# A change to a kernel

A Trainium2 kernel in Tile. Each change is traced through the code before it is run; then its result is given, and at the end why.

## The inputs

From the reference program:

~~~python
D_MODEL = 1024
BATCH = 1
SEQ = 512
DEPTH = 2
N_A_LAYERS = DEPTH // 2
N_B_LAYERS = DEPTH - N_A_LAYERS
EPS = 1e-6
EXPAND = 2
CONV_D = EXPAND * D_MODEL
CONV_WIDTH = 3
N_HEADS = 16
HEAD_DIM = D_MODEL // N_HEADS
N_KV_GROUPS = 4
HEADS_PER_GROUP = N_HEADS // N_KV_GROUPS
ATTN_D = N_HEADS * HEAD_DIM
KV_D = N_KV_GROUPS * HEAD_DIM
N_BRANCH = 3
N_KV_STREAMS = 6
ROT_DIM = HEAD_DIM // 4
ROPE_THETA = 500000.0
CMP_BLOCK = 32
CMP_STRIDE = 16
CMP_R = CMP_BLOCK // CMP_STRIDE
CMP_HIDDEN = 4 * HEAD_DIM
SLC_BLOCK = 64
SLC_RATIO = SLC_BLOCK // CMP_STRIDE
N_SELECT = 16
N_LOCAL = 2
WINDOW = 512
Q_BLOCK = 64
FORCE_SCORE = 1e4
kernel_name = "yoco_shortconv_nsa_hybrid"
_drawn_inputs = setup_inputs
def setup_inputs(seed: int = 0) -> dict:
    key = jax.random.key(seed)
    ks = jax.random.split(key, 20)
    f = jnp.float32
    nrm = lambda k, shape, s: jax.random.normal(k, shape, f) * s
    gain = lambda k, shape: 1.0 + 0.01 * jax.random.normal(k, shape, f)
    b_in_cols = ATTN_D + N_HEADS * N_BRANCH + ATTN_D
    return {
        "x": jax.random.normal(ks[0], (BATCH, SEQ, D_MODEL), f),
        "a_norm": gain(ks[1], (N_A_LAYERS, D_MODEL)),
        "a_w_in": nrm(ks[2], (N_A_LAYERS, D_MODEL, 4 * CONV_D), D_MODEL ** -0.5),
        "a_conv_w": nrm(ks[3], (N_A_LAYERS, CONV_WIDTH, CONV_D), CONV_WIDTH ** -0.5),
        "a_w_out": nrm(ks[4], (N_A_LAYERS, CONV_D, D_MODEL), CONV_D ** -0.5),
        "kv_norm": gain(ks[5], (D_MODEL,)),
        "w_kv": nrm(ks[6], (D_MODEL, N_KV_STREAMS * KV_D), D_MODEL ** -0.5),
        "cmp_pos_k": nrm(ks[7], (CMP_BLOCK, HEAD_DIM), 0.1),
        "cmp_w1_k": nrm(ks[8], (CMP_BLOCK * HEAD_DIM, CMP_HIDDEN), (CMP_BLOCK * HEAD_DIM) ** -0.5),
        "cmp_w2_k": nrm(ks[9], (CMP_HIDDEN, HEAD_DIM), CMP_HIDDEN ** -0.5),
        "cmp_pos_v": nrm(ks[10], (CMP_BLOCK, HEAD_DIM), 0.1),
        "cmp_w1_v": nrm(ks[11], (CMP_BLOCK * HEAD_DIM, CMP_HIDDEN), (CMP_BLOCK * HEAD_DIM) ** -0.5),
        "cmp_w2_v": nrm(ks[12], (CMP_HIDDEN, HEAD_DIM), CMP_HIDDEN ** -0.5),
        "b_norm": gain(ks[13], (N_B_LAYERS, D_MODEL)),
        "b_w_in": nrm(ks[14], (N_B_LAYERS, D_MODEL, b_in_cols), D_MODEL ** -0.5),
        "b_w_out": nrm(ks[15], (N_B_LAYERS, ATTN_D, D_MODEL), ATTN_D ** -0.5),
        "final_norm": gain(ks[16], (D_MODEL,)),
    }
def setup_inputs(seed=0):
    import zlib
    import numpy as np
    out = dict(_drawn_inputs(seed))
    spreads = {}
    factors = {'a_norm': 5.101,
     'kv_norm': 64.0,
     'cmp_pos_k': 46.581,
     'cmp_pos_v': 82.17,
     'b_norm': 64.0,
     'final_norm': 187.011}
    for name, (base, spread) in spreads.items():
        noise = np.random.default_rng([zlib.crc32(name.encode()), seed]).standard_normal(out[name].shape)
        drawn = base * np.exp(spread * noise) if base else spread * noise
        out[name] = __import__('jax').numpy.asarray(drawn.astype(out[name].dtype))
    for name, factor in factors.items():
        out[name] = (out[name] * factor).astype(out[name].dtype)
    return out
~~~

## The kernel

This version passes the check below.

~~~python
from contextlib import ExitStack
import numpy as np
import concourse.bass as bass
import concourse.tile as tile
from concourse import mybir
from concourse._compat import with_exitstack
F32 = mybir.dt.float32
F32R = mybir.dt.float32r
AF = mybir.ActivationFunctionType
OP = mybir.AluOpType
AX = mybir.AxisListType
T, D = 512, 1024
NT, KC = T // 128, D // 128
CD = 2048
NCT = CD // 128
H, G, HD = 16, 4, 64
EPS = 1e-6
BIG = 3e38
C_ID, C_C, C_S, C_CB, C_C1, C_KEEP = 0, 128, 640, 1152, 1280, 1408
C_PM, C_CM, C_END = 1408, 1536, 1664
S_KV, S_B, S_CONV, S_POS = 0, 8, 16, 64
S_A = 96
S_END = 104
NRAW = 3
HP = 30
F0, F1, N0, N1, B0, B1, B2, B3, X0, X1 = -0.011, 0.093, 0.747, 1.016, 0.256, 0.385, 0.175, 1.118, 0.332, -0.006
SC = 3
PB = (2, 3, 1, 2)
ORDER = "kkvvkkakbakvvkvcvbdvcvd"
Q0, Z0, Q1, Z1 = 3, 1, 7, 3
A0, A1 = 5, 46
def f(ap):
    return ap.bitcast(F32)
@with_exitstack
def trunk_kernel(
    ctx: ExitStack,
    tc: tile.TileContext,
    x: bass.AP,
    a_w_in: bass.AP,
    a_w_out: bass.AP,
    w_kv: bass.AP,
    w1k: bass.AP,
    w1v: bass.AP,
    w2k: bass.AP,
    w2v: bass.AP,
    b_w_in: bass.AP,
    b_w_out: bass.AP,
    final_norm: bass.AP,
    small: bass.AP,
    cst: bass.AP,
    out: bass.AP,
):
    nc = tc.nc
    pe, act, dve, pool = nc.tensor, nc.scalar, nc.vector, nc.gpsimd
    PSUM = bass.MemoryType.PSUM
    def sb(name, bufs, side="left", stack=ctx):
        return stack.enter_context(tc.tile_pool(name=name, bufs=bufs, side=side, reuse_waits="tile"))
    def ps(name, stack):
        return stack.enter_context(tc.tile_pool(name=name, bufs=1, space=PSUM, reuse_waits="tile"))
    keep = sb("keep", 1)
    rawp = sb("raw", NRAW)
    wp = sb("w", 3)
    x2 = keep.tile([128, NT, D], F32, name="x2")
    hh = keep.tile([128, KC, T], F32R, name="hh")
    hl = keep.tile([128, KC, T], F32R, name="hl")
    cs = keep.tile([128, C_KEEP], F32, name="cs")
    sm = keep.tile([128, S_END], F32, name="sm")
    eps = keep.tile([128, 1], F32, name="eps")
    stat = keep.tile([128, 16], F32, name="stat")
    causal = keep.tile([128, T], F32, name="causal")
    perm = keep.tile([128, 128], F32R, name="perm")
    bq = keep.tile([128, KC], F32, name="bq")
    ident = cs[:, C_ID:C_ID + 128]
    pool.memset(eps, EPS)
    pool.memset(causal[:, :T - 128], 0.0)
    nc.scalar.dma_start(ident, cst[:, C_ID:C_ID + 128])
    act.activation(stat[:, 15:16], eps, AF.Sqrt)
    def row_units(w, c0, a=KC, b=128, r0=0):
        return w[r0:r0 + a * 128, c0:c0 + b].rearrange("(a p) b -> p a b", p=128)
    class Stream:
        def __init__(self):
            self.units, self.tiles, self.raws, self.at, self.ld = [], [], [], 0, 0
            self.after = None
        def add(self, src, a, b, gain=None, pool_=None, tag="w", lo=None, parts=1):
            self.units.append((src, a, b, gain, pool_, tag, lo or dve, parts))
        def add_ready(self, src, a, b):
            self.units.append((src, a, b))
        def load(self, upto):
            while self.ld < min(upto, len(self.units)):
                src, a, b = self.units[self.ld][:3]
                if len(self.units[self.ld]) == 3:
                    self.raws.append(None)
                    self.ld += 1
                    continue
                w = a // (2 if self.units[self.ld][7] > 1 else 1)
                r = rawp.tile([128, a, b], F32, name="raw", padded_shape=[128, a, 1024 // a])
                for i in range(0, a, w):
                    self.last = nc.sync.dma_start(r[:, i:i + w], src[:, i:i + w])
                self.raws.append(r)
                self.ld += 1
        def split(self, upto):
            while self.at < min(upto, len(self.units)):
                self.load(self.at + 1)
                if len(self.units[self.at]) == 3:
                    src, a, b = self.units[self.at]
                    h = wp.tile([128, a, b], F32R, name="wh")
                    l = wp.tile([128, a, b], F32R, name="wl")
                    for i, x_ in enumerate((h, l)):
                        nc.sync.dma_start(f(x_), src[:, i].rearrange("p (a b) -> p a b", a=a))
                    self.tiles.append((h, l))
                    self.at += 1
                    continue
                src, a, b, gain, p_, tag, lo, parts = self.units[self.at]
                r = self.raws[self.at]
                q = p_ or wp
                h = q.tile([128, a, b], F32R, name=tag + "h")
                l = q.tile([128, a, b], F32R, name=tag + "l")
                w = a // parts
                for i in range(parts):
                    c = slice(i * w, i * w + w)
                    if gain is not None:
                        with tc.issue_after(self.after):
                            pool.tensor_mul(r[:, c], r[:, c], gain[:, c, None].to_broadcast([128, w, b]))
                    act.activation(h[:, c], r[:, c], AF.Copy)
                    lo.tensor_sub(l[:, c], r[:, c], f(h[:, c]))
                self.tiles.append((h, l))
                self.at += 1
        def split_in_parts(self):
            _, a, b, _, _, _, _, parts = self.units[self.at]
            r = self.raws[self.at]
            h = wp.tile([128, a, b], F32R, name="wh")
            l = wp.tile([128, a, b], F32R, name="wl")
            self.tiles.append((h, l))
            self.at += 1
            w = a // parts
            def part(i):
                c = slice(i * w, i * w + w)
                pin(dve.tensor_copy(h[:, c], r[:, c]))
                pin(pool.tensor_sub(l[:, c], r[:, c], f(h[:, c])))
            return part
        def get(self, i, ahead=2):
            self.load(i + ahead + NRAW)
            self.split(i + 1 + ahead)
            return self.tiles[i]
    pin = tc.keep_in_program_order
    def mm3(o, terms, pin=lambda ins: ins):
        n = 3 * len(terms)
        i = 0
        for (ah, al), (bh, bl) in terms:
            for a, b in ((ah, bh), (ah, bl), (al, bh)):
                pin(pe.matmul(o, lhsT=a, rhs=b, start=(i == 0), stop=(i == n - 1)))
                i += 1
    def proj(psum, w):
        wh, wl = w
        mm3(psum, [((wh[:, k, :], wl[:, k, :]), (hh[:, k, :], hl[:, k, :])) for k in range(KC)])
    def rstd(t):
        act.activation(stat[:, 4 + t:5 + t], stat[:, t:t + 1], AF.Sqrt, bias=eps, scale=1.0 / D)
        dve.reciprocal(stat[:, 8 + t:9 + t], stat[:, 4 + t:5 + t])
        return stat[:, 8 + t:9 + t]
    def to_columns(xn, t, psum):
        for half in range(2):
            p = psum.tile([128, 4, 128], F32, name="mm")
            for k in range(4):
                pe.transpose(p[:, k, :], xn[:, (half * 4 + k) * 128:(half * 4 + k + 1) * 128], ident)
            dst = (slice(None), slice(half * 4, half * 4 + 4), slice(t * 128, (t + 1) * 128))
            act.activation(hh[dst], p, AF.Copy)
            dve.tensor_sub(hl[dst], p, f(hh[dst]))
    ws = Stream()
    kd = ctx.enter_context(tc.tile_pool(name="kd", bufs=1, space=bass.MemoryType.DRAM))
    k_dram = kd.tile([2, 2, G * HD, T], F32, name="k_dram")
    NB = 6 * G
    wd = kd.tile([NB, 128, 2, 1024], F32, name="w_dram")
    ready = {}
    class Ahead:
        def __init__(self):
            self.units, self.slots, self.at, self.out = [], {}, 0, 0
        def add(self, key, src, a, b, gain=None):
            ready[key] = (wd[len(self.units)], a, b)
            self.units.append((src, a, b, gain))
        def load(self, n):
            if n < len(self.units):
                src, a, b, _ = self.units[n]
                r = vwp.tile([128, 2, a, b], F32, name=("vh0", "vl0", "vh1", "vl1")[n % 4])
                with tc.issue_after(ws.last.ins):
                    nc.sync.dma_start(r[:, 1], src)
                self.slots[n] = r
        def tick(self):
            n = self.at
            if n == 0:
                self.load(0)
                self.load(1)
            self.load(n + 2)
            if n < len(self.units):
                _, a, b, gain = self.units[n]
                r = self.slots[n]
                if gain is not None:
                    pool.tensor_mul(r[:, 1], r[:, 1], gain[:, :, None].to_broadcast([128, a, b]))
                act.activation(r[:, 0].bitcast(F32R), r[:, 1], AF.Copy)
                dve.tensor_sub(r[:, 1].bitcast(F32R), r[:, 1], r[:, 0])
            if 0 < n <= len(self.units):
                nc.sync.dma_start(wd[n - 1], self.slots.pop(n - 1).rearrange("p s a b -> p s (a b)"))
            self.at += 1
        def upto(self, share):
            while self.at < share * (len(self.units) + 1):
                self.tick()
    vw_stack = ExitStack()
    vwp = sb("vw", 1, "right", vw_stack)
    ps_stack = ExitStack()
    psum = ps_stack.enter_context(tc.tile_pool(name="ps_a", bufs=8, space=PSUM, reuse_waits="tile"))
    a_stack = ExitStack()
    ap_ = sb("a", 2, "right", a_stack)
    wop = sb("wo", 4, "right", a_stack)
    t_stack = ExitStack()
    tp_ = sb("t", 2, "right", t_stack)
    if True:
        index = {}
        order = []
        for i in range(NCT // 2):
            for c in (2 * i, 2 * i + 1):
                for m in (1, 2, 3, 0):
                    order.append(("in", m, c))
            if 0 < i < NCT // 2 - 1:
                order.insert(len(order) - 6, ("out", 2 * i - 2))
                order.insert(len(order) - 6, ("out", 2 * i - 1))
        order += [("out", c) for c in range(NCT - 4, NCT)]
        for o in order:
            index[o] = len(ws.units)
            if o[0] == "in":
                ws.add(row_units(a_w_in, o[1] * CD + o[2] * 128), KC, 128, None, parts=4 if len(ws.units) < 2 else 1)
            else:
                ws.add(a_w_out[o[1] * 128:(o[1] + 1) * 128, :].rearrange("p (a b) -> p a b", a=1), 1, 1024, None, wop, "wo")
        def load_x(t):
            nc.sync.dma_start(x2[:, t, :], x[t * 128:(t + 1) * 128, :])
        nc.scalar.dma_start(sm, small)
        load_x(0)
        load_x(1)
        ws.load(1)
        load_x(2)
        load_x(3)
        ws.load(3)
        for _ in range(4):
            p = psum.tile([128, 512], F32, name="mm")
            pe.matmul(p[:, :T - 128], lhsT=causal[:, :128], rhs=causal[:, :T - 128], start=True, stop=True)
        def norm_tile(t):
            xn = ap_.tile([128, D], F32, name="xn")
            act.activation(xn, x2[:, t, :], AF.Square, accum_out=stat[:, t:t + 1])
            dve.tensor_scalar(xn, x2[:, t, :], rstd(t), None, op0=OP.mult)
            return xn
        early = {}
        def early_half(half, m):
            c = slice(half * 256, half * 256 + 256)
            if half == 0:
                early[m] = psum.tile([128, T], F32, name="mm")
            wh, wl = ws.tiles[index["in", m, 0]]
            mm3(early[m][:, c], [((wh[:, k, :], wl[:, k, :]), (hh[:, k, c], hl[:, k, c])) for k in range(KC)], pin)
        def first_norm(t):
            xn = ap_.tile([128, D], F32, name="xn")
            pin(act.activation(xn, x2[:, t, :], AF.Square, accum_out=stat[:, t:t + 1]))
            pin(act.activation(stat[:, 4 + t:5 + t], stat[:, t:t + 1], AF.Sqrt, bias=eps, scale=1.0 / D))
            pin(dve.reciprocal(stat[:, 8 + t:9 + t], stat[:, 4 + t:5 + t]))
            pin(dve.tensor_scalar(xn, x2[:, t, :], stat[:, 8 + t:9 + t], None, op0=OP.mult))
            return xn
        def to_columns_scaled(xns, half, between=lambda k: None):
            ps_ = [psum.tile([128, 2, 256], F32, name="mm") for _ in range(KC // 2)]
            for i, xn in enumerate(xns):
                for k in range(KC):
                    pin(pe.transpose(ps_[k // 2][:, k % 2, i * 128:(i + 1) * 128], xn[:, k * 128:(k + 1) * 128], ident))
            for k in range(KC):
                between(k)
                p = ps_[k // 2][:, k % 2]
                c = slice(half * 256, half * 256 + 256)
                g = sm[:, S_A + k:S_A + k + 1]
                a = pin(act.activation(hh[:, k, c], p, AF.Copy, scale=g))
                b = pin(dve.scalar_tensor_tensor(hl[:, k, c], p, g, f(hh[:, k, c]), op0=OP.mult, op1=OP.subtract))
            return a, b
        xns = [first_norm(0), first_norm(1)]
        part = ws.split_in_parts()
        to_columns_scaled(xns, 0, lambda k: part(k // 2) if k % 2 == 0 else None)
        early_half(0, 1)
        part = ws.split_in_parts()
        for i in range(4):
            part(i)
        xns = [first_norm(2), first_norm(3)]
        early_half(0, 2)
        last_a, last_d = to_columns_scaled(xns, 1)
        start_stack = ExitStack()
        for ins in (last_a, last_d):
            start_stack.enter_context(tc.issue_after(ins.ins))
        early_half(1, 1)
        early_half(1, 2)
        pm = rawp.tile([128, C_END - C_KEEP], F32, name="raw", padded_shape=[128, 1024])
        nc.scalar.dma_start(pm, cst[:, C_KEEP:])
        act.activation(perm, pm[:, 0:128], AF.Copy)
        dve.tensor_copy(causal[:, T - 128:], pm[:, 128:256])
        pool.tensor_scalar(bq, sm[:, S_B:S_B + KC], -0.125, None, op0=OP.mult)
        nc.sync.dma_start(cs[:, C_C:], cst[:, C_C:C_KEEP])
        ys = {}
        def conv_tile(c):
            w = [sm[:, S_CONV + 3 * c + k:S_CONV + 3 * c + k + 1] for k in range(3)]
            for m in (1, 2, 3, 0):
                if c == 0 and m in early:
                    p = early[m]
                else:
                    p = psum.tile([128, T], F32, name="mm")
                    proj(p, ws.get(index["in", m, c]))
                if m == 1:
                    cc = tp_.tile([128, T], F32, name="cc")
                    act.activation(cc, p, AF.Copy)
                elif m == 2:
                    vp = tp_.tile([128, T + 2], F32, name="vp")
                    pool.memset(vp[:, 0:2], 0.0)
                    dve.tensor_mul(vp[:, 2:], p, cc)
                    cv = tp_.tile([128, T], F32, name="cv")
                    dve.tensor_scalar(cv, vp[:, 0:T], w[0], None, op0=OP.mult)
                    dve.scalar_tensor_tensor(cv, vp[:, 1:T + 1], w[1], cv, op0=OP.mult, op1=OP.add)
                    dve.scalar_tensor_tensor(cv, vp[:, 2:T + 2], w[2], cv, op0=OP.mult, op1=OP.add)
                elif m == 3:
                    sz = tp_.tile([128, T], F32, name="sz")
                    act.activation(sz, p, AF.Silu)
                else:
                    dve.tensor_mul(cv, p, cv)
                    dve.tensor_mul(cv, cv, sz)
                    yh = ap_.tile([128, T], F32R, name="yh", bufs=5)
                    yl = ap_.tile([128, T], F32R, name="yl", bufs=5)
                    act.activation(yh, cv, AF.Copy)
                    dve.tensor_sub(yl, cv, f(yh))
                    ys[c] = (yh, yl)
                yield
        def out_tile(i, t):
            w = [ws.get(index["out", c]) for c in (2 * i, 2 * i + 1)]
            for d in range(2):
                p = psum.tile([128, 512], F32, name="mm")
                terms = []
                for j, c in enumerate((2 * i, 2 * i + 1)):
                    terms.append(tuple((
                        tuple(a[:, t * 128:(t + 1) * 128] for a in ys[c]),
                        tuple(a[:, 0, d * 512:(d + 1) * 512] for a in w[j]),
                    )))
                mm3(p, terms)
                o = x2[:, t, d * 512:(d + 1) * 512]
                dve.tensor_add(o, p, o)
        vw = {}
        def v_unit(s, c0s):
            n = sum(w for _, _, w, _ in c0s)
            h = vwp.tile([128, KC, n], F32R, name=f"vh{s}")
            l = vwp.tile([128, KC, n], F32R, name=f"vl{s}")
            at = 0
            for src, c0, w, gain in c0s:
                r = rawp.tile([128, KC, w], F32, name="raw", padded_shape=[128, KC, 128])
                nc.sync.dma_start(r, row_units(src, c0, KC, w))
                pool.tensor_mul(r, r, gain[:, :, None].to_broadcast([128, KC, w]))
                act.activation(h[:, :, at:at + w], r, AF.Copy)
                dve.tensor_sub(l[:, :, at:at + w], r, f(h[:, :, at:at + w]))
                at += w
            vw[s] = (h, l)
        gkv, gb = sm[:, S_KV:S_KV + KC], sm[:, S_B:S_B + KC]
        ah = Ahead()
        for g in range(G):
            for j in range(2):
                ah.add(("q", g, j), row_units(b_w_in, g * 256 + j * 128), KC, 128, bq)
                ah.add(("z", g, j), row_units(b_w_in, 1072 + g * 256 + j * 128), KC, 128, gb)
                ah.add(("o", g, j), b_w_out[(2 * g + j) * 128:(2 * g + j + 1) * 128, :].rearrange("p (a b) -> p a b", a=1), 1, 1024)
        seen = 0
        for i in range(NCT // 2):
            n = 0
            if i == NCT // 2 - 2:
                v_unit(0, [(w_kv, 768, 128, gkv), (w_kv, 896, 128, gkv)])
                v_unit(1, [(w_kv, 1280, 128, gkv), (w_kv, 1408, 128, gkv), (b_w_in, 1024, 48, gb)])
            for c in (2 * i, 2 * i + 1):
                for _ in conv_tile(c):
                    n += 1
                    seen += 1
                    ah.upto(min(1.0, max(0.0, (seen - A0) / (A1 - A0))))
                    if seen == 4:
                        start_stack.close()
                    if n == 2 and 0 < i < NCT // 2 - 1:
                        for t in range(NT):
                            out_tile(i - 1, t)
    t_stack.close()
    kvp = sb("kv", 1)
    vt = kvp.tile([128, NT, 2, G, 128], F32R, name="vt")
    gates = kvp.tile([128, NT, 48], F32, name="gates")
    bs = Stream()
    bi = {}
    mark = kvp.tile([128, 1], F32, name="mark")
    bs.after = pool.tensor_scalar(mark, f(ys[NCT - 1][1][:, 0:1]), 0.5, None, op0=OP.mult).ins
    def add(key, *a, **k):
        bi[key] = len(bs.units)
        bs.add(*a, **k)
    def add_c(st, j):
        add(("c" + st, j), row_units(w_kv, (0 if st == "k" else 256) + j * 128), KC, 128, gkv)
    def add_w1(st, j):
        add(("w1" + st, j), row_units(w1k if st == "k" else w1v, 0, 4, 256, j * 512), 4, 256)
    def add_rk(s, j):
        add(("rk", s, j), row_units(w_kv, 512 + 512 * s + j * 128), KC, 128, gkv)
    for i, st in enumerate(ORDER):
        n = ORDER[:i].count(st)
        if st in "kv":
            if n in (0, 1):
                add_c(st, n)
            elif n in (3, 4):
                add_w1(st, (n - 3) * 2)
                add_w1(st, (n - 3) * 2 + 1)
        elif n == 0:
            add_rk("abcd".index(st) % 2, "abcd".index(st) // 2)
    def add_b(k, g):
        for j in range(2):
            bi[k, g, j] = len(bs.units)
            bs.add_ready(*ready[k, g, j])
    add_b("q", 0)
    for g in range(G):
        add_b("z", g)
        if g > 0:
            add_b("o", g - 1)
        if g + 1 < G:
            add_b("q", g + 1)
    add_b("o", G - 1)
    def rope(p, psum, nb, tmp, hi, lo, eng=dve):
        sw = psum.tile([128, T], F32, name="mm", bufs=nb)
        pe.matmul(sw, lhsT=perm, rhs=hi, start=True, stop=False)
        pe.matmul(sw, lhsT=perm, rhs=lo, start=False, stop=True)
        t1 = tmp.tile([128, T], F32, name="t1")
        t2 = tmp.tile([128, T], F32, name="t2")
        dve.tensor_mul(t1, p, cs[:, C_C:C_C + T])
        dve.tensor_mul(t2, sw, cs[:, C_S:C_S + T])
        eng.tensor_add(t1, t1, t2)
        return t1
    def v_tile(t):
        ts_ = slice(t * 128, (t + 1) * 128)
        for s in range(2):
            wh, wl = vw[s]
            n = 256 + 48 * s
            p = psum.tile([128, 512], F32, name="mm")
            mm3(p[:, :n], [((hh[:, k, ts_], hl[:, k, ts_]), (wh[:, k, :], wl[:, k, :])) for k in range(KC)])
            pv = p[:, :256].rearrange("p (g d) -> p g d", g=G)
            act.activation(vt[:, t, s, :, 0:HD], pv, AF.Copy)
            dve.tensor_sub(vt[:, t, s, :, HD:], pv, f(vt[:, t, s, :, 0:HD]))
            if s == 1:
                act.activation(gates[:, t, :], p[:, 256:304], AF.Copy)
    last = NCT // 2 - 1
    xns = {}
    for t in range(NT):
        out_tile(last - 1, t)
        out_tile(last, t)
        if t >= 2:
            to_columns(xns[t - 2], t - 2, psum)
        xns[t] = norm_tile(t)
    bs.load(2)
    v_tile(0)
    to_columns(xns[2], 2, psum)
    v_tile(1)
    to_columns(xns[3], 3, psum)
    a_stack.close()
    v_tile(2)
    v_tile(3)
    vw_stack.close()
    kvp2 = sb("kv2", 1)
    kc = kvp2.tile([128, G, 2, 64], F32R, name="kc")
    vc = kvp2.tile([128, 2, G, 128], F32R, name="vc")
    b_stack = ExitStack()
    bp = sb("b", 1, "right", b_stack)
    dve.memset(f(kc), 0.0)
    dve.memset(f(vc), 0.0)
    def compress(st):
        im = bp.tile([128, 16, 128], F32, name="im", bufs=2)
        imv = im.rearrange("p m (g n) -> p m g n", g=G)
        pool.memset(imv[:, :, :, 31:32], 0.0)
        for j in range(2):
            p = psum.tile([128, T], F32, name="mm")
            proj(p, bs.get(bi["c" + st, j]))
            kt = bp.tile([128, 2, T // 2], F32, name="kt", bufs=2)
            halves = p.rearrange("p (u l) -> p l u", l=2)
            for gh in range(2):
                for lp in range(2):
                    act.activation(kt[lp * 64:lp * 64 + 64, gh], halves[gh * 64:gh * 64 + 64, lp], AF.Copy)
            kv_ = kt.rearrange("p g (n m) -> p m g n", m=8)
            for mh in range(2):
                pos0 = S_POS + (0 if st == "k" else 16) + mh * 8
                pos = sm[:, pos0:pos0 + 8, None, None].to_broadcast([128, 8, 2, 31])
                dve.tensor_add(imv[:, mh * 8:mh * 8 + 8, 2 * j:2 * j + 2, 0:31], kv_[:, :, :, mh:mh + 31], pos)
            yield
        imh = bp.tile([128, 16, 128], F32R, name="imh", bufs=2)
        iml = bp.tile([128, 16, 128], F32R, name="iml", bufs=2)
        for q in range(2):
            act.activation(imh[:, 8 * q:8 * q + 8], im[:, 8 * q:8 * q + 8], AF.Copy)
            dve.tensor_sub(iml[:, 8 * q:8 * q + 8], im[:, 8 * q:8 * q + 8], f(imh[:, 8 * q:8 * q + 8]))
        w2r = bp.tile([128, 2, HD], F32, name="w2r")
        nc.scalar.dma_start(w2r, (w2k if st == "k" else w2v).rearrange("(a p) b -> p a b", p=128))
        w2h = bp.tile([128, 2, 2, HD], F32R, name="w2h", bufs=2)
        w2l = bp.tile([128, 2, 2, HD], F32R, name="w2l", bufs=2)
        src = w2r[:, :, None, :].to_broadcast([128, 2, 2, HD])
        act.activation(w2h, src, AF.Copy)
        dve.tensor_sub(w2l, src, f(w2h))
        yield
        p = psum.tile([128, 512], F32, name="mm")
        for j in range(4):
            wh, wl = bs.get(bi["w1" + st, j])
            for m in range(4):
                i0 = 4 * j + m
                for i, (a, b) in enumerate(((imh, wh), (imh, wl), (iml, wh))):
                    pe.matmul(p[:, :256], lhsT=a[:, i0, :], rhs=b[:, m, :], start=(i0 == 0 and i == 0), stop=(i0 == 15 and i == 2))
            if j == 1:
                yield
        hid = bp.tile([128, 256], F32, name="hid")
        act.activation(hid, p[:, :256], AF.Gelu_apprx_tanh)
        yield
        pt = psum.tile([128, 2, 128], F32, name="mm", padded_shape=[128, 4, 128])
        for j in range(2):
            pe.transpose(pt[:, j, :], hid[:, j * 128:(j + 1) * 128], ident)
        hth = bp.tile([128, 2, 128], F32R, name="hth")
        htl = bp.tile([128, 2, 128], F32R, name="htl")
        act.activation(hth, pt, AF.Copy)
        dve.tensor_sub(htl, pt, f(hth))
        if st == "k":
            yield
            p = psum.tile([128, 128], F32, name="mm", padded_shape=[128, 512])
            mm3(p, [((w2h[:, j].rearrange("p r d -> p (r d)"), w2l[:, j].rearrange("p r d -> p (r d)")), (hth[:, j, :], htl[:, j, :])) for j in range(2)])
            pg = p.rearrange("p (g n) -> p g n", g=G)
            for r in range(2):
                rows = slice(64 * r, 64 * r + 64)
                cols = slice(32 * r, 32 * r + 32)
                act.activation(kc[rows, :, 0, cols], pg[rows], AF.Copy)
                dve.tensor_sub(kc[rows, :, 1, cols], pg[rows], f(kc[rows, :, 0, cols]))
        else:
            yield
            p = psum.tile([HD, 128], F32, name="mm", padded_shape=[128, 512])
            mm3(p, [((w2h[:, j, 0, :], w2l[:, j, 0, :]), (hth[:, j, :], htl[:, j, :])) for j in range(2)])
            vT = bp.tile([HD, G, 4, 32], F32, name="vT")
            act.activation(vT, p.rearrange("p (g n) -> p g n", g=G)[:, :, None, :].to_broadcast([HD, G, 4, 32]), AF.Copy)
            yield
            p = psum.tile([128, G, HD], F32, name="mm", padded_shape=[128, 8, HD])
            for g in range(G):
                pe.transpose(p[:, g, :], vT[:, g].rearrange("p r n -> p (r n)"), ident[0:HD, 0:HD])
            for r in range(2):
                rows = slice(64 * r, 64 * r + 64)
                act.activation(vc[rows, r, :, 0:HD], p[rows], AF.Copy)
                dve.tensor_sub(vc[rows, r, :, HD:], p[rows], f(vc[rows, r, :, 0:HD]))
        yield
    def rope_keys(s, j):
        p = psum.tile([128, T], F32, name="mm")
        proj(p, bs.get(bi["rk", s, j]))
        hi = bp.tile([128, T], F32R, name="khi", bufs=2)
        lo = bp.tile([128, T], F32R, name="klo", bufs=2)
        act.activation(hi, p, AF.Copy)
        dve.tensor_sub(lo, p, f(hi))
        yield
        r = rope(p, psum, 8, bp, hi, lo)
        hi = bp.tile([128, T], F32R, name="rhi", bufs=2)
        lo = bp.tile([128, T], F32R, name="rlo", bufs=2)
        act.activation(hi, r, AF.Copy)
        dve.tensor_sub(lo, r, f(hi))
        nc.sync.dma_start(k_dram[s, 0, j * 128:j * 128 + 128], f(hi))
        nc.sync.dma_start(k_dram[s, 1, j * 128:j * 128 + 128], f(lo))
        yield
    gens = {"k": compress("k"), "v": compress("v")}
    for i, st in enumerate("abcd"):
        gens[st] = rope_keys(i % 2, i // 2)
    act.activation(gates, gates, AF.Sigmoid)
    pool.tensor_scalar(gates, gates, 0.5, None, op0=OP.mult)
    for st in ORDER:
        next(gens[st], None)
    b_stack.close()
    ps_stack.close()
    cp = sb("c", 1, "right", ctx)
    psum = ps("ps_c", ctx)
    K = {}
    def load_k(g):
        K[g] = []
        for i, nm in enumerate(("kh", "kl")):
            k = cp.tile([128, 2, T], F32R, name=nm, bufs=2)
            for r in range(2):
                nc.gpsimd.dma_start(k[64 * r:64 * r + 64], k_dram[:, i, g * HD:(g + 1) * HD].rearrange("s p t -> p s t").bitcast(F32R))
            K[g].append(k)
    QS, PC, SZ, Y = {}, {}, {}, {}
    def q_group(g):
        mb, m1 = (cs[:, c:c + 128].rearrange("p (t n) -> p t n", t=NT)[:, :, None, :].to_broadcast([128, NT, w_, 32])
                  for c, w_ in ((C_CB, 2), (C_C1, 4)))
        e = cp.tile([128, T], F32, name="e").rearrange("p (t h n) -> p t h n", t=NT, h=4)
        for j in range(2):
            p = psum.tile([128, T], F32, name="mm", bufs=PB[3])
            wh, wl = bs.get(bi["q", g, j])
            n = 0
            for k in range(KC):
                for a, b in ((wh, hh), (wh, hl), (wl, hh)):
                    pe.matmul(p, lhsT=a[:, k, :], rhs=b[:, k, :], start=(n == 0), stop=(n == 23))
                    n += 1
                if k % 2 == 1:
                    yield
            hi = cp.tile([128, T], F32R, name="qhi")
            lo = cp.tile([128, T], F32R, name="qlo")
            act.activation(hi, p, AF.Copy)
            dve.tensor_sub(lo, p, f(hi))
            yield
            r = rope(p, psum, PB[3], cp, hi, lo, pool if g and j == 0 else dve)
            sc = psum.tile([128, NT, 2, 64], F32, name="mm", bufs=PB[3])
            for t in range(NT):
                ts_ = slice(t * 128, (t + 1) * 128)
                pe.matmul(sc[:, t].rearrange("p a n -> p (a n)"), lhsT=hi[:, ts_], rhs=kc[:, g].rearrange("p a n -> p (a n)"), start=True, stop=False)
                pe.matmul(sc[:, t, 0, :], lhsT=lo[:, ts_], rhs=kc[:, g, 0, :], start=False, stop=True)
                if t % 2 == 1:
                    yield
            ej = e[:, :, 2 * j:2 * j + 2, :]
            dve.tensor_add(ej, sc[:, :, 0].rearrange("p t (b n) -> p t b n", b=2), mb)
            dve.tensor_add(ej, sc[:, :, 1].rearrange("p t (b n) -> p t b n", b=2), ej)
            for h2 in range(2):
                q = cp.tile([128, T], F32R, name="qs", bufs=6)
                a, b = slice(64 * h2, 64 * h2 + 64), slice(64 - 64 * h2, 128 - 64 * h2)
                act.activation(q[a], r[a], AF.Copy)
                (pool if g else dve).tensor_sub(q[b], r[a], f(q[a]))
                QS[4 * g + 2 * j + h2] = q
        ef = e.rearrange("p t h n -> p (t h) n")
        st = cp.tile([128, 3, 16], F32, name="cst")
        dve.tensor_reduce(st[:, 0], ef, axis=AX.X, op=OP.min)
        pool.tensor_sub(ef, st[:, 0, :, None].to_broadcast([128, 16, 32]), ef)
        yield
        yield
        act.activation(e, e, AF.Exp)
        pool.tensor_mul(e, e, m1)
        yield
        yield
        dve.tensor_reduce(st[:, 1], ef, axis=AX.X, op=OP.add)
        dve.tensor_scalar(st[:, 1], st[:, 1], 1e-30, None, op0=OP.max)
        dve.reciprocal(st[:, 2], st[:, 1])
        gv = gates.rearrange("p t (h b) -> p t h b", b=3)[:, :, 4 * g:4 * g + 4, 0]
        dve.tensor_mul(st[:, 2].rearrange("p (t h) -> p t h", t=NT), st[:, 2].rearrange("p (t h) -> p t h", t=NT), gv)
        pool.tensor_mul(ef, ef, st[:, 2, :, None].to_broadcast([128, 16, 32]))
        yield
        pc = cp.tile([128, NT, 4, 2, 32], F32R, name="pc", bufs=1)
        act.activation(pc[:, :, :, 0, :], e, AF.Copy)
        dve.tensor_sub(pc[:, :, :, 1, :], e, f(pc[:, :, :, 0, :]))
        PC[g] = pc
        yield
    def z_group(g):
        z = cp.tile([128, 2, T], F32, name="sz")
        for j in range(2):
            p = psum.tile([128, T], F32, name="mm", bufs=PB[3])
            wh, wl = bs.get(bi["z", g, j])
            n = 0
            for k in range(KC):
                for a, b in ((wh, hh), (wh, hl), (wl, hh)):
                    pe.matmul(p, lhsT=a[:, k, :], rhs=b[:, k, :], start=(n == 0), stop=(n == 23))
                    n += 1
                if k % 2 == 1:
                    if k == KC - 1:
                        act.activation(z[:, j, :], p, AF.Tanh, scale=0.5)
                    yield
            dve.scalar_tensor_tensor(z[:, j, :], z[:, j, :], 1.0, p, op0=OP.add, op1=OP.mult)
            SZ[g] = z
        yield
    def out_rows(gs, t, parts=((0, 512), (512, 512)), after=lambda c: None, tag="mm", bufs=PB[3]):
        w = {g: [bs.get(bi["o", g, j], ahead=1) for j in range(2)] for g in gs}
        ts_ = slice(t * 128, (t + 1) * 128)
        for c0, cn in parts:
            p = psum.tile([128, 512], F32, name=tag, bufs=bufs)
            c = slice(c0, c0 + cn)
            n = 0
            for g in gs:
                yh, yl = Y[g]
                for j in range(2):
                    wh, wl = (a[:, 0, c] for a in w[g][j])
                    for a, b in ((yh, wh), (yh, wl), (yl, wh)):
                        pe.matmul(p[:, :cn], lhsT=a[:, j, ts_], rhs=b, start=(n == 0), stop=(n == 6 * len(gs) - 1))
                        n += 1
                if g != gs[-1]:
                    yield
            dve.tensor_add(x2[:, t, c], p[:, :cn], x2[:, t, c])
            after(c)
            yield
    def out_group(g, t):
        yield from out_rows((g,), t)
    def scaled(t, dma):
        xn = rawp.tile([128, D], F32, name="raw")
        act.activation(xn, x2[:, t, :], AF.Square, accum_out=stat[:, t:t + 1])
        rstd(t)
        for c in (slice(0, 512), slice(512, D)):
            dve.scalar_tensor_tensor(xn[:, c], x2[:, t, c], stat[:, 8 + t:9 + t], gf[:, c], op0=OP.mult, op1=OP.mult)
            dma.dma_start(out[t * 128:(t + 1) * 128, c], xn[:, c])
    def last_rows(t, parts, ends, tag, bufs):
        xn = f(wp.tile([128, KC, 128], F32R, name="wh" if t else "wl").rearrange("p a b -> p (a b)"))
        s = cp.tile([128, 8], F32, name="fin", bufs=2)
        done = []
        def piece(c):
            k, n = len(done), c.stop - c.start
            done.append(c)
            junk = cp.tile([128, T], F32, name="P", bufs=8)
            act.activation(junk[:, :n], x2[:, t, c], AF.Square, accum_out=s[:, k:k + 1])
            fn = AF.Sqrt if len(done) == len(parts) else AF.Identity
            act.activation(s[:, 3 + k:4 + k], s[:, k:k + 1], fn, bias=s[:, 2 + k:3 + k] if k else eps, scale=1.0 / D)
            dve.tensor_mul(xn[:, c], x2[:, t, c], gf[:, c])
        drain(out_rows((G - 1,), t, parts, piece, tag, bufs))
        k = 2 + len(parts)
        dve.reciprocal(s[:, 7:8], s[:, k:k + 1])
        for c, eng, dma in ends:
            if eng is act:
                act.activation(xn[:, c], xn[:, c], AF.Copy, scale=s[:, 7:8])
            else:
                dve.tensor_scalar(xn[:, c], xn[:, c], s[:, 7:8], None, op0=OP.mult)
            dma.dma_start(out[t * 128:(t + 1) * 128, c], xn[:, c])
    exps, subs = [], []
    def flush(q):
        while q:
            q.pop(0)()
    class Step:
        def __init__(self, g, qi):
            self.g, self.qi, self.n = g, qi, (qi + 1) * 128
            self.P = {}
            self.st = cp.tile([128, 3, 8], F32, name="st", bufs=2)
        def front(self, h, s):
            g, qi, n = self.g, self.qi, self.n
            q = QS[4 * g + h][:, qi * 128:(qi + 1) * 128]
            p = psum.tile([128, T], F32, name="s", bufs=PB[0])
            pe.matmul(p[:, :n], lhsT=q, rhs=K[g][0][:, s, :n], start=True, stop=False)
            pe.matmul(p[:, :n], lhsT=q, rhs=K[g][1][:, s, :n], start=False, stop=True)
            i = 2 * h + s
            if qi % 2:
                P = cp.tile([128, T], F32, name="P", bufs=8)
            else:
                P = cp.tile([128, 384], F32, name="Pb", bufs=8)
            self.P[h, s] = P
            dve.tensor_tensor_reduce(P[:, :n], p[:, :n], causal[:, T - n:], 1.0, BIG, OP.add, OP.min, self.st[:, 0, i:i + 1])
            exps.append(lambda: act.activation(
                P[:, :n], P[:, :n], AF.Exp, bias=self.st[:, 0, i:i + 1], scale=-1.0, accum_out=self.st[:, 1, i:i + 1]))
        def norm(self, h0):
            g, qi, n = self.g, self.qi, self.n
            c = slice(2 * h0, 2 * h0 + 4)
            dve.reciprocal(self.st[:, 2, c], self.st[:, 1, c])
            gv = gates[:, qi].rearrange("p (h b) -> p h b", b=3)[:, 4 * g + h0:4 * g + h0 + 2, 1:3]
            rv = self.st[:, 2, c].rearrange("p (h b) -> p h b", b=2)
            dve.tensor_mul(rv, rv, gv)
            for s in range(2):
                for h in (h0, h0 + 1):
                    P = self.P[h, s]
                    i = 2 * h + s
                    if h >= SC and (g, qi) != (G - 1, 0):
                        act.activation(P[:, :n], P[:, :n], AF.Copy, scale=self.st[:, 2, i:i + 1])
                    else:
                        dve.tensor_scalar(P[:, :n], P[:, :n], self.st[:, 2, i:i + 1], None, op0=OP.mult)
        def back(self):
            g, qi = self.g, self.qi
            O = psum.tile([128, 512], F32, name="o", bufs=PB[2])
            first = True
            pend = None
            def pv(x, first):
                (ph, pl), kt, s = x
                w = vt[:, kt, s, g, :]
                pe.matmul(O, lhsT=w, rhs=ph, start=first, stop=False)
                pe.matmul(O, lhsT=w, rhs=pl, start=False, stop=False)
            for s in range(2):
                for kt in range(qi + 1):
                    flush(subs)
                    p = psum.tile([128, 4, 128], F32, name="pt", bufs=PB[1])
                    for h in range(4):
                        pe.transpose(p[:, h, :], self.P[h, s][:, kt * 128:(kt + 1) * 128], ident)
                    ph = cp.tile([128, 4, 128], F32R, name="ph", bufs=2)
                    pl = cp.tile([128, 4, 128], F32R, name="pl", bufs=2)
                    act.activation(ph, p, AF.Copy)
                    flush(exps)
                    subs.append(lambda p=p, ph=ph, pl=pl: dve.tensor_sub(pl, p, f(ph)))
                    if pend is not None:
                        pv(pend, first)
                        first = False
                    pend = ((ph.rearrange("p h q -> p (h q)"), pl.rearrange("p h q -> p (h q)")), kt, s)
                    yield
            flush(subs)
            p = psum.tile([128, 2, 128], F32, name="pt", bufs=PB[1], padded_shape=[128, 4, 128])
            for j in range(2):
                pe.transpose(p[:, j, :], f(PC[g][:, qi, 2 * j:2 * j + 2].rearrange("p h a n -> p (h a n)")), ident)
            pct = cp.tile([128, 2, 128], F32R, name="pct", bufs=1)
            act.activation(pct, p, AF.Copy)
            pv(pend, first)
            yield
            Ov = O.rearrange("p (a b t) -> p a b t", a=2, b=2)
            for b in range(2):
                pe.matmul(Ov[:, :, b, :], lhsT=vc[:, b, g, :], rhs=pct, start=False, stop=(b == 1))
            tmp = cp.tile([64, 2, 2, 128], F32, name="t2")
            act.activation(tmp, Ov[64:128], AF.Copy)
            o = cp.tile([128, 2, 128], F32, name="om")
            for b in range(2):
                dve.tensor_add(o[64 * b:64 * b + 64], Ov[0:64, :, b, :], tmp[:, :, b, :])
            qs_ = slice(qi * 128, (qi + 1) * 128)
            dve.tensor_mul(o, o, SZ[g][:, :, qs_])
            if g not in Y:
                Y[g] = (cp.tile([128, 2, T], F32R, name="yh"), cp.tile([128, 2, T], F32R, name="yl"))
            yh, yl = Y[g]
            act.activation(yh[:, :, qs_], o, AF.Copy)
            (dve if qi or g == G - 1 else pool).tensor_sub(yl[:, :, qs_], o, f(yh[:, :, qs_]))
            yield
    def chain(*gens):
        for x_ in gens:
            yield from x_
    def drain(gen):
        for _ in gen:
            pass
    load_k(0)
    q_gen = q_group(0)
    for _ in range(Q0):
        next(q_gen)
    z_gen = z_group(0)
    for _ in range(Z0):
        next(z_gen)
    for _ in range(Q1):
        next(q_gen)
    for _ in range(Z1):
        next(z_gen)
    drain(q_gen)
    gf = None
    TAIL = {2: ((G - 2,), 3, (G - 2,), 2, (G - 2,), 1), 1: ((G - 2,), 0, (G - 1,), 3), 0: ((G - 1,), 2)}
    prev = None
    steps = [(g, qi) for g in range(G) for qi in (3, 2, 1, 0)]
    for g, qi in steps:
        if qi == 3:
            if g + 1 < G:
                load_k(g + 1)
            fill, nf = (z_group(g), 9) if g else (z_gen, 9 - Z0 - Z1)
        elif g == G - 1:
            a = TAIL[qi]
            fill, nf = chain(*(out_rows(*a[k:k + 2]) for k in range(0, len(a), 2))), len(a)
            if qi == 1:
                gf = rawp.tile([128, D], F32, name="raw")
                nc.sync.dma_start(gf, bass.AP(tensor=final_norm.tensor, offset=final_norm.offset, ap=[[0, 128], [1, D]]))
        elif qi == 2 and g > 0:
            fill, nf = chain(*(out_group(g - 1, t) for t in (3, 2, 1, 0))), 8
        elif g + 1 < G:
            if qi == 1:
                q_gen = q_group(g + 1)
            fill, nf = q_gen, {2: 0, 1: 9, 0: 10}[qi]
        st = Step(g, qi)
        back = prev.back() if prev else iter(())
        nb = 2 * (prev.qi + 1) + 2 if prev else 0
        todo = [(F0 + F1 * k, "f", k) for k in range(8)]
        todo += [(N0, "n", 0), (N1, "n", 2)]
        b0, b1 = (B0, B1) if qi == 3 else (B2, B3)
        todo += [(b0 + (b1 - b0) * (j + 0.5) / nb, "b", j) for j in range(nb)]
        todo += [(X1 + (j + X0) / nf, "x", j) for j in range(nf)]
        for _, what, j in sorted(todo):
            if what != "x":
                with tc.high_priority(offset=HP):
                    if what == "f":
                        flush(exps)
                        st.front(j // 2, j % 2)
                        flush(subs)
                    elif what == "n":
                        flush(exps)
                        st.norm(j)
                    elif what == "b":
                        next(back, None)
            else:
                next(fill, None)
                flush(subs)
        drain(back)
        if qi == 3:
            drain(fill)
            if g > 0:
                drain(q_gen)
        if g == G - 1:
            drain(fill)
        prev = st
    back = prev.back()
    with tc.high_priority(offset=HP):
        act.activation(stat[:, 15:16], prev.st[:, 1, 7:8], AF.Sqrt)
        drain(back)
    lo, hi = slice(0, 512), slice(512, D)
    scaled(3, nc.sync)
    scaled(2, nc.sync)
    with tc.high_priority(offset=HP):
        last_rows(1, ((0, 512), (512, 512)), ((slice(0, D), act, nc.scalar),), "mm", PB[3])
        last_rows(0, ((0, 512), (512, 256), (768, 256)), ((lo, act, nc.scalar), (hi, dve, nc.sync)), "pt", PB[1])
def _constants():
    c = np.zeros((128, C_END), np.float32)
    c[:, C_ID:C_ID + 128] = np.eye(128)
    inv = (500000.0 ** (-np.arange(0, 16, 2) / 16.0)).astype(np.float32)
    ang = (np.arange(T, dtype=np.float32)[:, None] * inv[None, :]).astype(np.float64)
    cos, sin = np.cos(ang).T, np.sin(ang).T
    c[:, C_C:C_C + T] = 1.0
    for r in (0, 64):
        for i in range(8):
            c[r + i + 8, C_PM + r + i] = 1.0
            c[r + i, C_PM + r + i + 8] = 1.0
        c[r:r + 8, C_C:C_C + T] = cos
        c[r + 8:r + 16, C_C:C_C + T] = cos
        c[r:r + 8, C_S:C_S + T] = -sin
        c[r + 8:r + 16, C_S:C_S + T] = sin
    p = np.arange(128)
    c[:, C_CM:C_CM + 128] = np.where(p[None, :] > p[:, None], BIG, 0.0)
    for t in range(NT):
        for n in range(32):
            ok = (16 * n + 31 <= t * 128 + p) & (n < 31)
            c[:, C_CB + 32 * t + n] = np.where(ok, 0.0, BIG)
            c[:, C_C1 + 32 * t + n] = np.where(ok, 1.0, 0.0)
    return c
def kernel(**inputs):
    import concourse.bacc as _bacc
    from concourse.bass_utils import run_bass_kernel_spmd as _run
    a = {k: np.asarray(v) for k, v in inputs.items()}
    def cols(v):
        return v.reshape(-1, 128).T
    def pos(v):
        p = v.reshape(16, 2, HD).transpose(1, 2, 0)
        return [p.reshape(128, 16)]
    conv = a["a_conv_w"].reshape(3, NCT, 128).transpose(2, 1, 0).reshape(128, 48)
    small = np.concatenate([cols(a["kv_norm"]), cols(a["b_norm"]), conv] + pos(a["cmp_pos_k"]) + pos(a["cmp_pos_v"]) + [cols(a["a_norm"])], axis=1)
    arrays = {
        "x": a["x"].reshape(T, D),
        "a_w_in": a["a_w_in"].reshape(D, 4 * CD),
        "a_w_out": a["a_w_out"].reshape(CD, D),
        "w_kv": a["w_kv"],
        "w1k": a["cmp_w1_k"],
        "w1v": a["cmp_w1_v"],
        "w2k": a["cmp_w2_k"],
        "w2v": a["cmp_w2_v"],
        "b_w_in": a["b_w_in"].reshape(D, 2096),
        "b_w_out": a["b_w_out"].reshape(D, D),
        "final_norm": a["final_norm"].reshape(1, D),
        "small": small,
        "cst": _constants(),
    }
    nc = _bacc.Bacc("TRN2", target_bir_lowering=False, num_devices=1)
    ins, args = {}, []
    for name, v in arrays.items():
        v = np.ascontiguousarray(v)
        ins[f"in_{name}_dram"] = v
        args.append(nc.dram_tensor(f"in_{name}_dram", v.shape, mybir.dt.from_np(v.dtype), kind="ExternalInput").ap())
    o = nc.dram_tensor("out_0_dram", (T, D), F32, kind="ExternalOutput").ap()
    with tile.TileContext(nc) as tc:
        trunk_kernel(tc, *args, o)
    r = _run(nc, [ins], core_ids=[0])
    return r.results[0]["out_0_dram"].reshape(1, T, D)
~~~

## The check

Each version is built for the chip and then run in the instruction-level simulator with its race detector on. The run must end, and the outputs must be finite and agree with the reference within bounds. A version can fail by a data race, a semaphore race, a deadlock, NaN or inf, wrong values, a read of memory that it has not written, or a refusal by the build. The simulator fills memory that was never written with NaN and refuses most reads of bytes that still belong to an earlier tile. Tile gives a tile its slot at its first write; tiles of one tag take their slots in the order in which the code first writes them, while other ready work may be reordered; a deadlock over slots is found when the kernel is built.

## Change 1, to the kernel above

~~~diff
--- before.py
+++ after.py
@@ -414,7 +414,6 @@
             add_b("o", g - 1)
         if g + 1 < G:
             add_b("q", g + 1)
-    add_b("o", G - 1)
     def rope(p, psum, nb, tmp, hi, lo, eng=dve):
         sw = psum.tile([128, T], F32, name="mm", bufs=nb)
         pe.matmul(sw, lhsT=perm, rhs=hi, start=True, stop=False)
@@ -648,7 +647,7 @@
             SZ[g] = z
         yield
     def out_rows(gs, t, parts=((0, 512), (512, 512)), after=lambda c: None, tag="mm", bufs=PB[3]):
-        w = {g: [bs.get(bi["o", g, j], ahead=1) for j in range(2)] for g in gs}
+        w = {g: last_w if g == G - 1 else [bs.get(bi["o", g, j], ahead=1) for j in range(2)] for g in gs}
         ts_ = slice(t * 128, (t + 1) * 128)
         for c0, cn in parts:
             p = psum.tile([128, 512], F32, name=tag, bufs=bufs)
@@ -788,6 +787,9 @@
     def chain(*gens):
         for x_ in gens:
             yield from x_
+    def once(fn):
+        fn()
+        yield
     def drain(gen):
         for _ in gen:
             pass
@@ -804,7 +806,9 @@
         next(z_gen)
     drain(q_gen)
     gf = None
-    TAIL = {2: ((G - 2,), 3, (G - 2,), 2, (G - 2,), 1), 1: ((G - 2,), 0, (G - 1,), 3), 0: ((G - 1,), 2)}
+    both = (G - 2, G - 1)
+    TAIL = {2: ((G - 2,), 1, (G - 2,), 0), 1: (both, 3), 0: (both, 2)}
+    last_w = []
     prev = None
     steps = [(g, qi) for g in range(G) for qi in (3, 2, 1, 0)]
     for g, qi in steps:
@@ -814,7 +818,15 @@
             fill, nf = (z_group(g), 9) if g else (z_gen, 9 - Z0 - Z1)
         elif g == G - 1:
             a = TAIL[qi]
-            fill, nf = chain(*(out_rows(*a[k:k + 2]) for k in range(0, len(a), 2))), len(a)
+            fill, nf = chain(*(out_rows(*a[k:k + 2]) for k in range(0, len(a), 2))), 4
+            if qi == 2:
+                for j in range(2):
+                    c = slice(2 * j, 2 * j + 2)
+                    for i, a in enumerate((hh, hl)):
+                        nc.sync.dma_start(f(a[:, c, :]), ready["o", g, j][0][:, i].rearrange("p (a b) -> p a b", a=2))
+                    last_w.append([a[:, c, :].rearrange("p a b -> p (a b)")[:, None, :] for a in (hh, hl)])
+            elif qi == 0:
+                fill, nf = chain(fill, once(lambda: scaled(3, nc.sync))), 5
             if qi == 1:
                 gf = rawp.tile([128, D], F32, name="raw")
                 nc.sync.dma_start(gf, bass.AP(tensor=final_norm.tensor, offset=final_norm.offset, ap=[[0, 128], [1, D]]))
@@ -860,10 +872,9 @@
         act.activation(stat[:, 15:16], prev.st[:, 1, 7:8], AF.Sqrt)
         drain(back)
     lo, hi = slice(0, 512), slice(512, D)
-    scaled(3, nc.sync)
-    scaled(2, nc.sync)
     with tc.high_priority(offset=HP):
         last_rows(1, ((0, 512), (512, 512)), ((slice(0, D), act, nc.scalar),), "mm", PB[3])
+        scaled(2, nc.sync)
         last_rows(0, ((0, 512), (512, 256), (768, 256)), ((lo, act, nc.scalar), (hi, dve, nc.sync)), "pt", PB[1])
 def _constants():
     c = np.zeros((128, C_END), np.float32)
~~~

### Trace

1. Hunks in order.
- `add_b("o", G - 1)` is removed: the stream `bs` no longer carries the two output-weight units of group 3 (tags `wh`, `wl`).
- `out_rows` takes `last_w` for g == G-1 instead of `bs.get(bi["o", g, j], ahead=1)`.
- `once` is added, a one-yield generator.
- `TAIL` becomes {2: (2,) row 1, (2,) row 0; 1: (2,3) row 3; 0: (2,3) row 2}. `last_w = []` is added.
- In the step loop at g=3, nf is fixed at 4. At qi=2 four DMAs write `hh` and `hl` from `ready["o", g, j][0]`, and views of them go into `last_w`. At qi=0 `scaled(3)` is chained on, with nf 5.
- In the ending, `scaled(3)` is gone and `scaled(2)` moves between the two `last_rows` calls.

2. New operand shapes. `ready[key][0]` is `wd[n]`, shape [128, 2, 1024]. `[:, i]` is [128, 1024] and the rearrange with a=2 gives [128, 2, 512]. The destination `hh[:, 0:2, :]` or `hh[:, 2:4, :]` is [128, 2, 512]. Flattening two adjacent k rows gives [128, 1024], and `[:, None, :]` gives [128, 1, 1024]. `out_rows` takes `a[:, 0, c]`, [128, 512] in F32R, the same form as a stream tile. Index i=0 is the high half and goes to `hh`, i=1 the low half to `hl`, matching `wd` slot 0 = rounded and slot 1 = remainder. These shapes fit.

3. Are `hh` and `hl` still needed when overwritten? Their readers late in the code are `q_group` and `z_group`. `q_group(3)` is started at g=2, qi=1 and drained at g=3, qi=3 by `drain(q_gen)`. `z_group(3)` is the fill of that step and is drained by `drain(fill)`. Both are traced before the DMAs at g=3, qi=2, so each DMA is a write after traced reads of a tracked tile, and Tile puts the wait in. The later matmuls on `last_w` are tracked reads of the same tile. That place is sound.

4. Stream order with the units removed. The last units are z3_0, z3_1, o2_0, o2_1. `get` for z3_1 splits three tiles ahead (z3_1, o2_0, o2_1), which is three slots of `wh`. `last_rows(1)` takes one more `wh` and `last_rows(0)` one more `wl`, reusing z3_1's slots after its matmuls. Nothing circular there.

5. Coverage of x2. Row 3 gets groups 2 and 3 at qi=1; row 2 gets both at qi=0. Row 1 gets group 2 at qi=2 and group 3 in `last_rows(1)`. Row 0 gets group 2 at qi=2 and group 3 in `last_rows(0)`. Each row gets both groups once. `a` is rebound in the inner loop, but the `chain(*(...))` call already consumed the tuple, and nf no longer reads it. Arithmetic is complete if it runs.

6. Now the lifetime of Y. The code creates it with `Y[g] = (cp.tile([128, 2, T], F32R, name="yh"), cp.tile([128, 2, T], F32R, name="yl"))`, and `cp = sb("c", 1, "right", ctx)`. No `bufs=` is given, so `yh` and `yl` have one slot each. Y[3]'s first write is `act.activation(yh[:, :, qs_], o, AF.Copy)` in `back()` of step (3,3), traced during step (3,2). It can take the slot only when Y[2] is released, and the release depends on every accessor of Y[2].

7. Who reads Y[2] in the passing code? At qi=2 rows 3, 2 and 1, each with `gs=(2,)`, and at qi=1 row 0, also `gs=(2,)`. Row 0 is traced after Y[3]'s first write, yet its matmuls need only Y[2], the weights and an `mm` bank. They can be scheduled while Y[3]'s write waits, and then the slot comes free. So a late reader is not fatal in itself.

8. Who reads Y[2] now? Rows 1 and 0 at qi=2 (four `mm` tiles, none needing Y[3]), then row 3 at qi=1 and row 2 at qi=0 with `gs=(2,3)`. In `out_rows` a single PSUM tile is opened per part:
`p = psum.tile([128, 512], F32, name=tag, bufs=bufs)`, then `for g in gs:` six matmuls on Y[2], six on Y[3], and only afterwards `dve.tensor_add(x2[:, t, c], p[:, :cn], x2[:, t, c])`. Tag is `mm` and bufs is PB[3] = 2.

9. By hand, call the tiles pA (row 3, columns 0–511), pB (row 3, 512–1023), pC (row 2, 0–511), pD (row 2, 512–1023). Tiles of one tag are first written in code order.
- pA takes one bank: six matmuls on Y[2] can run; the next six need Y[3].
- pB takes the other bank: six on Y[2] run; the next six need Y[3].
- pC's first write is a Y[2] matmul. It needs a bank of `mm`, so pA or pB must be released, which needs their Y[3] matmuls and the add.
- Those need Y[3]'s `yh`, whose first write needs the single `yh` slot.
- That slot needs Y[2] released, and Y[2] is still to be read by pC's and pD's first matmuls.
The chain closes: pC → pA/pB → Y[3] → Y[2] released → pC.

10. Can reordering escape? Could pC be written before pA? No, the order within the tag is fixed. Could the Y[3] matmuls of pA be skipped ahead? They need Y[3] data. Could another `mm` bank exist? PB gives s 2, pt 3, o 1, mm 2, which is all eight banks, and the tag is limited to two anyway. Could Y[3] use another slot? One slot only. With row 3 alone held in two banks it would have worked; row 2 makes four such parts over two banks. The cycle does not depend on priorities.

11. Remaining places. `scaled(3)` at qi=0 uses `gf`, which is assigned at qi=1; the closure runs after that. It takes a `raw` slot: `gf` holds one of three and `xn` another, so there is room. `once` yields once and fits nf=5, with `drain(fill)` behind it. `scaled(2)` reads x2 row 2 after its adds by tracked dependence. None of these comes before the slot cycle.

12. Weighing. The overwrite of `hh`/`hl` looked the riskiest, and step 3 closes it. The fused rows keep Y[2] alive until row 2 while row 3's two open accumulators wait for Y[3], with one slot for `yh` and two banks for `mm`. The forecast is that the scheduler finds no way to place pC or Y[3] and the build reports a deadlock over slots.

Verdict before the run: it deadlocks (chance of passing: 4 in 100).

### Result

The version deadlocked.

~~~text
DeadlockException: Deadlock detected!
Tile yh_7001 (needed by I-7003, InstActivation from kernel.py::784) is waiting for a slot of tag 'yh' (without tag= or offset=, a tile's tag is its name) of pool 'c' (bufs=1); all of that tag's slots are held by yh_6238.
Tile om_7172 (needed by I-7173, InstTensorTensor from kernel.py::778) is waiting for a slot of tag 'om' (without tag= or offset=, a tile's tag is its name) of pool 'c' (bufs=1); all of that tag's slots are held by om_6997.
Tile o_7203 (needed by I-7241, InstMatmult from kernel.py::745) is waiting for a slot of tag 'o' (without tag= or offset=, a tile's tag is its name) of pool 'ps_c' (bufs=1); all of that tag's slots are held by o_7032.
Tile ph_7267 (needed by I-7269, InstActivation from kernel.py::755) is waiting for a slot of tag 'ph' (without tag= or offset=, a tile's tag is its name) of pool 'c' (bufs=2); all of that tag's slots are held by ph_7209, ph_7237.
Tile mm_7184 (needed by I-7185, InstMatmult from kernel.py::661) is waiting for a slot of tag 'mm' (without tag= or offset=, a tile's tag is its name) of pool 'ps_c' (bufs=2); all of that tag's slots are held by mm_7013, mm_7095.
Tile pt_7346 (needed by I-7347, InstMatmult from kernel.py::752) is waiting for a slot of tag 'pt' (without tag= or offset=, a tile's tag is its name) of pool 'ps_c' (bufs=3); all of that tag's slots are held by pt_7262, pt_7286, pt_7337.
If the tiles on a line above must be live at the same time, raise bufs= for their tag or give some of them another tag.
  line 935, in kernel: with tile.TileContext(nc) as tc:
~~~

## Trying a fix

Steps 6 to 9 found this. `yh_7001` is Y[3], `yh_6238` is Y[2], and `mm_7184` waits behind `mm_7013` and `mm_7095`, row 3's two accumulators. Y[3] needs storage apart from Y[2]'s slot. Rows 4 and 5 of `hh` and `hl` are idle by then and need no extra space.

~~~diff
--- before.py
+++ after.py
@@ -780,5 +780,8 @@
             dve.tensor_mul(o, o, SZ[g][:, :, qs_])
             if g not in Y:
-                Y[g] = (cp.tile([128, 2, T], F32R, name="yh"), cp.tile([128, 2, T], F32R, name="yl"))
+                if g == G - 1:
+                    Y[g] = (hh[:, 4:6, :], hl[:, 4:6, :])
+                else:
+                    Y[g] = (cp.tile([128, 2, T], F32R, name="yh"), cp.tile([128, 2, T], F32R, name="yl"))
             yh, yl = Y[g]
             act.activation(yh[:, :, qs_], o, AF.Copy)
~~~

Y[3] no longer waits for Y[2], so row 3's sums can finish and free both `mm` banks for row 2. The views have the old shape and dtype, and the weights occupy only rows 0 to 3. Overwriting `hh` and `hl` is the new risk, but the last projections are traced earlier and `SZ[3]` already depends on the z projection. No space is added. A hidden fault elsewhere in the tail remains possible, though unlikely. Chance of passing: 92 in 100.

The patched version passed the check.

The pass confirms that the build finds slots for both fused rows, and that the race detector and the value comparison accept Y[3] in `hh` and `hl`; the patched version was not run on a chip. The patch cures the fault for the check. It keeps all of the change and gives up no overlap beyond a wait for the last projections, which `SZ[3]` already needs. The printed code shows no other place to mend.

## Why change 1 failed

The rule that decides the case is that a tile is first written only when a slot of its tag is free, and a slot is freed only after the last use of the tile in it. The build's message names the waiting tiles and the holders of their slots. In the passing kernel `yh` also had one slot, but each `TAIL` part read a single group. No accumulator that held an `mm` bank for Y[3] stood before a reader of Y[2].

On a chip. The build stops while the instructions are being ordered, so no program exists and nothing reaches a chip.

The trace in hindsight. The forecast of a deadlock was right. Step 9 decided it, with steps 6 and 8 supplying the single slot and the accumulators opened before the Y[3] matmuls. Recounted: two groups by two units by three products give 12 matmuls per part, six per group; two rows by two parts give pA to pD; PB sums to 8. Step 10's remark that row 3 alone would have worked was not run. Step 3's finding that `hh` and `hl` may be overwritten after `qi=3` is supported by the patched version, which puts both the output weights and Y[3] there. The trace named no second fault, and the patched version met none.

To carry over. When a change accumulates two groups in one PSUM tile, list the parts opened before the later group's data exists, compare them with the tag's banks, and check whether a part still waiting for a bank keeps the earlier group's only slot alive that the later group must take.
